# Overlap of the last group's attention tail with the first two output-projection slabs, with the mixed activations reloaded through in_lo and weight rounding moved one slab earlier

A Trainium2 kernel in raw Bass, reviewed for correctness before it was run.

## The reference

~~~python
import jax, jax.numpy as jnp
from jax import lax
import numpy as np
D_MODEL = 2048
BATCH = 1
SEQ = 512
DEPTH = 1
D_MIX = D_MODEL
HEAD_DIM = 64
RWKV_WIDTH = D_MIX // 2
FOX_WIDTH = D_MIX - RWKV_WIDTH
RWKV_HEADS = RWKV_WIDTH // HEAD_DIM
FOX_HEADS = FOX_WIDTH // HEAD_DIM
DECAY_LORA = max(32, int(round(1.8 * D_MODEL ** 0.5 / 32)) * 32)
ICLR_LORA = max(32, int(round(1.8 * D_MODEL ** 0.5 / 32)) * 32)
GATE_LORA = max(32, int(round(0.6 * D_MODEL ** 0.8 / 32)) * 32)
RWKV_COLS = 3 * RWKV_WIDTH + DECAY_LORA + ICLR_LORA + GATE_LORA
FOX_COLS = 3 * FOX_WIDTH + FOX_HEADS
N_IN = RWKV_COLS + FOX_COLS
D_FF = -(-(8 * D_MODEL) // (3 * 256)) * 256
PLE_DIM = 256
BLOCK_Q = 128
RMS_EPS = 1e-6
GN_EPS = 64e-5
kernel_name = "rwkv7_fox_hybrid_layer"
def rmsnorm(x, g, eps=RMS_EPS):
    xf = x.astype(jnp.float32)
    y = xf * lax.rsqrt(jnp.mean(xf * xf, axis=-1, keepdims=True) + eps)
    return (y * g.astype(jnp.float32)).astype(x.dtype)
def token_shift(u):
    return jnp.pad(u, ((0, 0), (1, 0), (0, 0)))[:, :-1]
def rwkv7_scan(r, w, k, v, kk, a):
    b, s, h, n = r.shape
    seq_first = lambda t: jnp.swapaxes(t, 0, 1)
    def step(state, inp):
        r_t, w_t, k_t, v_t, kk_t, a_t = inp
        sa = jnp.einsum('bhvk,bhk->bhv', state, -kk_t)
        state = (state * w_t[:, :, None, :]
                 + sa[..., None] * (kk_t * a_t)[:, :, None, :]
                 + v_t[..., None] * k_t[:, :, None, :])
        y_t = jnp.einsum('bhvk,bhk->bhv', state, r_t)
        return state, y_t
    state0 = jnp.zeros((b, h, n, n), jnp.float32)
    _, y = lax.scan(step, state0, tuple(seq_first(t) for t in (r, w, k, v, kk, a)))
    return seq_first(y)
def rwkv7_mix(u, mu, w0, w2, a0, a2, g2, k_k, k_a, r_k, lnx_g, lnx_b):
    b, s, _ = u.shape
    u = (u + (token_shift(u) - u) * mu).astype(jnp.float32)
    r, k, v, xw, xa, xg = jnp.split(
        u, np.cumsum([RWKV_WIDTH, RWKV_WIDTH, RWKV_WIDTH, DECAY_LORA, ICLR_LORA]).tolist(), axis=-1)
    w_log = -jax.nn.softplus(-(w0 + jnp.tanh(xw) @ w2)) - 0.5
    decay = jnp.exp(-jnp.exp(w_log))
    a = jax.nn.sigmoid(a0 + xa @ a2)
    g = jax.nn.sigmoid(xg) @ g2
    heads = lambda t: t.reshape(b, s, RWKV_HEADS, HEAD_DIM)
    kk = heads(k * k_k)
    kk = kk / jnp.maximum(jnp.linalg.norm(kk, axis=-1, keepdims=True), 1e-12)
    k = k * (1.0 + (a - 1.0) * k_a)
    rh, kh, vh = heads(r), heads(k), heads(v)
    y = rwkv7_scan(rh, heads(decay), kh, vh, kk, heads(a))
    mean = jnp.mean(y, axis=-1, keepdims=True)
    var = jnp.mean(jnp.square(y - mean), axis=-1, keepdims=True)
    y = ((y - mean) * lax.rsqrt(var + GN_EPS)).reshape(b, s, RWKV_WIDTH) * lnx_g + lnx_b
    bonus = jnp.sum(rh * kh * r_k, axis=-1, keepdims=True) * vh
    y = (y + bonus.reshape(b, s, RWKV_WIDTH)) * g
    return y
def fox_mix(u, q_norm_g, k_norm_g, fgate_b):
    b, s, _ = u.shape
    q, k, v, f_raw = jnp.split(u, [FOX_WIDTH, 2 * FOX_WIDTH, 3 * FOX_WIDTH], axis=-1)
    heads = lambda t: t.reshape(b, s, FOX_HEADS, HEAD_DIM).astype(jnp.float32)
    q = rmsnorm(heads(q), q_norm_g)
    k = rmsnorm(heads(k), k_norm_g)
    v = heads(v)
    log_f = jax.nn.log_sigmoid(f_raw.astype(jnp.float32) + fgate_b)
    c = jnp.cumsum(log_f, axis=1).transpose(0, 2, 1)
    scale = HEAD_DIM ** -0.5
    outs = []
    for blk in range(s // BLOCK_Q):
        s0, s1 = blk * BLOCK_Q, (blk + 1) * BLOCK_Q
        scores = jnp.einsum('bqhd,bkhd->bhqk', q[:, s0:s1], k[:, :s1]) * scale
        bias = c[:, :, s0:s1, None] - c[:, :, None, :s1]
        causal = jnp.arange(s1)[None, :] <= (s0 + jnp.arange(BLOCK_Q))[:, None]
        scores = jnp.where(causal, scores + bias, -jnp.inf)
        probs = jax.nn.softmax(scores, axis=-1)
        outs.append(jnp.einsum('bhqk,bkhd->bqhd', probs, v[:, :s1]))
    return jnp.concatenate(outs, axis=1).reshape(b, s, FOX_WIDTH)
def setup_inputs(seed: int = 0) -> dict:
    key = jax.random.key(seed)
    ks = jax.random.split(key, 32)
    nrm = lambda k, shape, sc: jax.random.normal(k, shape, jnp.float32) * sc
    uni = lambda k, shape, lo, hi: jax.random.uniform(k, shape, jnp.float32, lo, hi)
    L = DEPTH
    return {
        "x": nrm(ks[0], (BATCH, SEQ, D_MODEL), 1.0),
        "p": nrm(ks[1], (DEPTH, BATCH, SEQ, PLE_DIM), 1.0),
        "attn_norm_g": 1.0 + nrm(ks[2], (L, D_MODEL), 0.02),
        "w_in": nrm(ks[3], (L, D_MODEL, N_IN), D_MODEL ** -0.5),
        "shift_mu": uni(ks[4], (L, RWKV_COLS), 0.0, 1.0),
        "w0": uni(ks[5], (L, RWKV_WIDTH), -6.0, 1.0),
        "w2": nrm(ks[6], (L, DECAY_LORA, RWKV_WIDTH), 0.5 * DECAY_LORA ** -0.5),
        "a0": nrm(ks[7], (L, RWKV_WIDTH), 0.1),
        "a2": nrm(ks[8], (L, ICLR_LORA, RWKV_WIDTH), 0.5 * ICLR_LORA ** -0.5),
        "g2": nrm(ks[9], (L, GATE_LORA, RWKV_WIDTH), GATE_LORA ** -0.5),
        "k_k": 0.85 + nrm(ks[10], (L, RWKV_WIDTH), 0.05),
        "k_a": 1.0 + nrm(ks[11], (L, RWKV_WIDTH), 0.05),
        "r_k": nrm(ks[12], (L, RWKV_HEADS, HEAD_DIM), 0.1),
        "lnx_g": 1.0 + nrm(ks[13], (L, RWKV_WIDTH), 0.02),
        "lnx_b": nrm(ks[14], (L, RWKV_WIDTH), 0.02),
        "q_norm_g": 1.0 + nrm(ks[15], (L, HEAD_DIM), 0.02),
        "k_norm_g": 1.0 + nrm(ks[16], (L, HEAD_DIM), 0.02),
        "fgate_b": uni(ks[17], (L, FOX_HEADS), 1.0, 6.0),
        "w_out": nrm(ks[18], (L, D_MIX, D_MODEL), D_MIX ** -0.5),
        "ffn_norm_g": 1.0 + nrm(ks[19], (L, D_MODEL), 0.02),
        "w_gate": nrm(ks[20], (L, D_MODEL, D_FF), D_MODEL ** -0.5),
        "w_up": nrm(ks[21], (L, D_MODEL, D_FF), D_MODEL ** -0.5),
        "w_down": nrm(ks[22], (L, D_FF, D_MODEL), D_FF ** -0.5),
        "ple_proj": nrm(ks[23], (L, PLE_DIM, D_MODEL), PLE_DIM ** -0.5),
        "ple_norm_g": 1.0 + nrm(ks[24], (L, D_MODEL), 0.02),
        "ple_gate_norm_g": 1.0 + nrm(ks[25], (L, D_MODEL), 0.02),
        "ple_gate_w": nrm(ks[26], (L, D_MODEL, D_MODEL), D_MODEL ** -0.5),
        "ple_gate_b": nrm(ks[27], (L, D_MODEL), 0.02),
    }
def reference(x, p, attn_norm_g, w_in, shift_mu, w0, w2, a0, a2, g2, k_k, k_a, r_k,
              lnx_g, lnx_b, q_norm_g, k_norm_g, fgate_b, w_out, ffn_norm_g, w_gate,
              w_up, w_down, ple_proj, ple_norm_g, ple_gate_norm_g, ple_gate_w, ple_gate_b):
    h = x
    for i in range(DEPTH):
        u = rmsnorm(h, attn_norm_g[i]) @ w_in[i]
        u_rwkv, u_fox = u[..., :RWKV_COLS], u[..., RWKV_COLS:]
        y_rwkv = rwkv7_mix(u_rwkv, shift_mu[i], w0[i], w2[i], a0[i], a2[i], g2[i],
                           k_k[i], k_a[i], r_k[i], lnx_g[i], lnx_b[i])
        y_fox = fox_mix(u_fox, q_norm_g[i], k_norm_g[i], fgate_b[i])
        y = jnp.concatenate([y_rwkv, y_fox], axis=-1).astype(h.dtype)
        h = h + y @ w_out[i]
        hn = rmsnorm(h, ffn_norm_g[i])
        h = h + (jax.nn.silu(hn @ w_gate[i]) * (hn @ w_up[i])) @ w_down[i]
        e = rmsnorm(p[i] @ ple_proj[i], ple_norm_g[i])
        gate = jax.nn.sigmoid(rmsnorm(h, ple_gate_norm_g[i]) @ ple_gate_w[i] + ple_gate_b[i])
        h = h + gate * e
    return h
_drawn_inputs = setup_inputs
def setup_inputs(seed=0):
    import zlib
    import numpy as np
    out = dict(_drawn_inputs(seed))
    spreads = {}
    factors = {'attn_norm_g': 3.745,
     'w2': 6.316,
     'a0': 3.718,
     'k_k': 24.826,
     'k_a': 2.961,
     'lnx_g': 46.332,
     'lnx_b': 49.682,
     'q_norm_g': 8.0,
     'k_norm_g': 8.0,
     'ffn_norm_g': 4.532,
     'ple_norm_g': 56.64,
     'ple_gate_norm_g': 64.0,
     'ple_gate_b': 64.0}
    for name, (base, spread) in spreads.items():
        noise = np.random.default_rng([zlib.crc32(name.encode()), seed]).standard_normal(out[name].shape)
        drawn = base * np.exp(spread * noise) if base else spread * noise
        out[name] = __import__('jax').numpy.asarray(drawn.astype(out[name].dtype))
    for name, factor in factors.items():
        out[name] = (out[name] * factor).astype(out[name].dtype)
    return out
~~~

## The kernel before

This version passed the check below.

Parts that the change does not touch are left out, as marked.

~~~python
from contextlib import ExitStack
import math
import concourse.bass as bass
from concourse import mybir
F32 = mybir.dt.float32
F32R = mybir.dt.float32r
BF16 = mybir.dt.bfloat16
U32 = mybir.dt.uint32
ALU = mybir.AluOpType
ACT = mybir.ActivationFunctionType
AX = mybir.AxisListType
P = 128
SEQ = 512
D_MODEL = 2048
KT = D_MODEL // P
HALF = KT // 2
TT = SEQ // P
HD = 64
GROUPS = 4
GH = 4
LORA = 96
LORA_SLABS = 4
GROUP_SLABS = 12
IN_SLABS = LORA_SLABS + GROUPS * GROUP_SLABS
OUT_SLABS = D_MODEL // P
D_FF = 5632
CHUNKS = 4
CF = D_FF // P // CHUNKS
DOWN_HALVES = (6, CF - 6)
N_OUT = IN_SLABS
N_FFN = N_OUT + OUT_SLABS
CHUNK_SLABS = 2 * CF + OUT_SLABS
N_PROJ = N_FFN + CHUNKS * CHUNK_SLABS
PROJ_SLABS = 2
PROJ_TILES = 8
N_GATE = N_PROJ + PROJ_SLABS
TILE_GATE = N_PROJ + PROJ_SLABS * PROJ_TILES
LEVELS = 6
ROUND_AT, SUBTRACT_AT = ((0, 8), (0, 3)), ((0, 8), (2, 4))
ITEMS_START, ITEM_STEPS = 5, 5
PARTS = {"scores": 0, "exp": 1, "scale": 2, "turn": 7, "values": 9}
R0_STAGES, Y0_STAGES, U_STAGE, Y_STAGE, TURN_STAGE = (7, 9), (11, 13), 18, 19, 23
STAGES = 24
NORM_X, NORM_FFN, NORM_GATE, NORM_E = 1, 2, 3, 4
DECAY = math.exp(-0.5)
RMS_EPS, GN_EPS = 1e-6, 64e-5
C_ID, C_ONE, C_BLK, C_STRICT, C_INCL, C_LEVEL, C_COL = [P * i for i in (0, 1, 2, 3, 4, 5, 5 + LEVELS + 1)]
PAR = {}
# ... lines 49 to 51 left out
N_PAR = sum(w for _, w in PAR.values())
MU_K, MU_R, MU_V, K_K, K_A, R_K, W0, A0, LN_G, LN_B = range(10)
NG_PAR = 10
# ... lines 55 to 57 left out
def layer(nc, d):
    sems = {}
    def S(name):
        if name not in sems:
            sems[name] = nc.alloc_semaphore(name)
# ... lines 63 to 72 left out
    f32 = lambda name, shape: nc.dram_tensor(name, shape, F32)
# ... lines 74 to 161 left out
    LM = sb("LM", [P, 2, 2, 2, P])
    RM = sb("RM", [P, 2, 2, 2, P])
# ... lines 164 to 171 left out
    psum = [nc.alloc_psum_tensor(f"bank{i}", [P, SEQ], F32) for i in range(8)]
# ... lines 173 to 181 left out
    CB_RMS, CB_GN, CB_KK, CB_ZERO = range(4)
# ... lines 183 to 286 left out
    def pe_finish(pe, s, kt, gp):
# ... lines 288 to 290 left out
        if s == 0 and kt in (4, 6):
# ... lines 292 to 296 left out
            else:
                pe.wait_ge(S("y_rwkv_ready"), 2 * gp + 1)
            for k in range(2):
                last = nc.tensor.matmul(aux[:], g2_t[:, k, tok(ft)], sig_g[:, k, :], start=k == 0, stop=k == 1)
            last.then_inc(S("g_done"), 1)
    def attention_item(s, kt, part):
        st = KT * s + kt - ITEMS_START - PARTS[part]
        return st // ITEM_STEPS if st % ITEM_STEPS == 0 and 0 <= st < 4 * TT * ITEM_STEPS else None
    def pe_attention(pe, s, kt, gp):
        q = attention_item(s, kt, "scores")
        if q is not None:
# ... lines 308 to 321 left out
            nc.tensor.matmul(bank[:, tok(i)], id16[:, 0:P], id16[:, P:2 * P],
                             start=False, stop=True, skip_group_check=True).then_inc(S("scores_done"), 1)
        q = attention_item(s, kt, "turn")
        if q is not None:
# ... lines 326 to 337 left out
        if q is not None and q % TT == TT - 1:
# ... lines 339 to 343 left out
            if j == 2:
                pe.wait_ge(S("o_ready"), 2 * gp + 1)
            for kb in range(TT):
                last = nc.tensor.matmul(b7[hp(j), kb * P:SEQ], fv_tok[:, kb, j * HD:(j + 1) * HD],
# ... lines 348 to 360 left out
    def pe_recurrence(pe, s, kt, g):
# ... lines 362 to 383 left out
        if k == 3:
            pe.wait_ge(S("R_ready"), 2 * g + 2)
            pe.wait_ge(S("bk_tok_ready"), b + 1)
            grams(b6, R_t, tt, 0).then_inc(S("RM_done"), 1)
        if k == 4:
            if tt == 0 and later:
                pe.wait_ge(S("o_ready"), 2 * g)
            grams(b7, R_t, tt, 1).then_inc(S("RM_done"), 1)
        if k == 5:
            pe.wait_ge(S("TT0_ready"), b + 1)
# ... lines 394 to 473 left out
    def act_rwkv_prep(act, s, kt, g):
# ... lines 475 to 502 left out
        if kind == 2 and kt == 5:
            act.wait_ge(S("bonus_done"), f + 1)
            if not (isinstance(g, int) and g == 0):
                act.wait_ge(S("y_plus_bonus"), 2 * g)
            nc.scalar.activation(bonus[:, ft, :], aux[:], ACT.Copy).then_inc(S("bonus_ready"), 1)
        if s == 3 and kt == 5:
            act_values(act, g, 0)
# ... lines 510 to 517 left out
    def act_fox_prep(act, s, kt, g):
# ... lines 519 to 521 left out
        if 0 <= c < 4 and kt == 2:
            act.wait_ge(tile_evacuated, LORA_SLABS + GROUP_SLABS * g + s)
            nc.scalar.activation(t1[:], u_t[:, 1:SEQ + 1], ACT.Square).then_inc(S("fox_square_ready"), 1)
        if 0 <= c < 4 and kt == 5:
# ... lines 526 to 530 left out
        if c == 4 and kt == 5:
            act_fox_values(act, 2 * g, 0)
    def act_finish(act, s, kt, gp):
        if s == 0 and kt == 2:
            act_fox_values(act, 2 * gp + 1, 1)
    def act_attention(act, s, kt, gp):
        q = attention_item(s, kt, "exp")
        if q is not None:
# ... lines 539 to 555 left out
    def act_recurrence(act, s, kt, g):
# ... lines 557 to 559 left out
        if k == 0:
            act.wait_ge(S("bk_turned"), b + 1)
            if tt > 0:
                act.wait_ge(S("state_step_done"), 3 * g + tt)
            nc.scalar.activation(bk_tok[:], v4(b6), ACT.Copy).then_inc(S("bk_tok_ready"), 1)
        if k == 5:
            act.wait_ge(S("T0_done"), b + 1)
            nc.scalar.activation(T_inv[:], v4(b3), ACT.Copy).then_inc(S("T_ready"), 1)
        if 6 <= k < 6 + 2 * LEVELS and (k - 6) % 2 == 0:
            m = (k - 6) // 2 + 1
            act.wait_ge(S("X_done"), LEVELS * b + m)
            nc.scalar.activation(X_t[:], v4(b4), ACT.Copy).then_inc(S("X_ready"), 1)
        if k == R0_STAGES[1]:
            act.wait_ge(S("R0_done"), b + 1)
            nc.scalar.activation(R0_t[:], b7[:, 0:GH * HD], ACT.Copy).then_inc(S("R0_ready"), 1)
        if k == U_STAGE:
            act.wait_ge(S("U_done"), b + 1)
            nc.scalar.activation(U_t[:], b7[:, GH * HD:2 * GH * HD], ACT.Copy).then_inc(S("U_ready"), 1)
        if k == Y_STAGE:
            act.wait_ge(S("y_stats_ready"), b + 1)
# ... lines 580 to 587 left out
    def evacuate(dve, n, par2):
        dve.wait_ge(weights_used, 2 * n + 2)
        return nc.vector.tensor_tensor(u_t[:, 1:SEQ + 1], psum[par2][:], rstd_x[:], ALU.mult)
    def dve_arrival_rwkv(dve, s, g):
# ... lines 592 to 598 left out
        if s == 1 and not (isinstance(g, int) and g == 0):
            dve.wait_ge(S("fox_v_turned"), 2 * g)
        evacuate(dve, n, (s - 1) % 2).then_inc(tile_evacuated, 1)
        if kind == 1:
            dve.wait_ge(S("K_ready"), f + 1)
        if kind == 2:
            dve.wait_ge(S("bonus_done"), f + 1)
        dve.wait_ge(tile_evacuated, n + 1)
        nc.vector.tensor_tensor(t1[:], u_t[:, 0:SEQ], u_t[:, 1:SEQ + 1], ALU.subtract).then_inc(S("shift_ready"), 1)
        if s == 1:
            dve.wait_ge(S("g_par_landed"), 16 * (g + 1))
# ... lines 610 to 616 left out
        if kind == 1:
            if ft == 0 and not (isinstance(g, int) and g == 0):
                dve.wait_ge(S("y_rwkv_stored"), 32 * g)
            nc.vector.scalar_tensor_tensor(out=R_t[:, ft, :], in0=t1[:], scalar=gp_col(MU_R),
                                           in1=u_t[:, 1:SEQ + 1], op0=ALU.mult, op1=ALU.add
# ... lines 622 to 625 left out
            dve.wait_ge(S("rk_ready"), f + 1)
            nc.vector.tensor_tensor(R_t[:, ft, :], R_t[:, ft, :], d_t[:], ALU.mult).then_inc(S("R_ready"), 1)
        if kind == 2:
            nc.vector.scalar_tensor_tensor(out=t2[:], in0=t1[:], scalar=gp_col(MU_V), in1=u_t[:, 1:SEQ + 1],
# ... lines 630 to 677 left out
    def dve_arrival_fox(dve, s, g):
# ... lines 679 to 683 left out
        if c == 5:
            dve.wait_ge(S("fox_v_turned"), 2 * g + 1)
        evacuate(dve, n, (s - 1) % 2).then_inc(tile_evacuated, 1)
    def dve_fox_prep(dve, s, kt, g):
        c = s - 7
        if 0 <= c < 4 and kt == 6:
# ... lines 690 to 695 left out
            ins.then_inc(S("fox_qk_ready"), 1)
    def dve_finish(dve, s, kt, gp):
        if s == 0 and kt in (4, 6):
            ft = (kt - 4) // 2
            dve.wait_ge(S("g_done"), 2 * gp + ft + 1)
            dve.wait_ge(S("y_plus_bonus"), 2 * gp + ft + 1)
            nc.vector.tensor_tensor(R_t[:, ft, :], R_t[:, ft, :], aux[:], ALU.mult).then_inc(S("y_rwkv_ready"), 1)
    def dve_attention(dve, s, kt, gp):
        q = attention_item(s, kt, "scores")
        if q is not None:
# ... lines 706 to 714 left out
        if q is not None and q % (2 * TT) == 2 * TT - 1:
            j = q // TT
            dve.wait_ge(S("pv_done"), 4 * gp + j + 1)
            if j == 1:
                dve.wait_ge(S("o_stored"), 32 * gp + 1)
            nc.vector.tensor_copy(o_t[:, j // 2, :], b7[:]).then_inc(S("o_ready"), 1)
    def dve_recurrence(dve, s, kt, g):
        tt, k = stage_of(s, kt)
# ... lines 723 to 784 left out
    def pool_rwkv_prep(pool, s, kt, g):
        if s % 3 == 0 and kt == 11:
            pool.wait_ge(S("d_ready"), 2 * g + s // 3 + 1)
            nc.gpsimd.tensor_tensor(sg_t[:], d_t[:], sg_t[:], ALU.subtract).then_inc(S("d_prev_ready"), 1)
    def pool_finish(pool, s, kt, gp):
        if s == 0 and kt in (3, 5):
# ... lines 791 to 815 left out
    def dve_arrival_lora(dve, m):
# ... lines 817 to 820 left out
        if m == 3:
            dve.wait_ge(S("lora_mixed"), 2)
        evacuate(dve, m, m % 2).then_inc(tile_evacuated, 1)
        dve.wait_ge(S("shift_ready"), m + 1)
        if m == 2:
# ... lines 826 to 832 left out
        if m == 0:
# ... lines 834 to 841 left out
            nc.vector.scalar_tensor_tensor(out=cf[fs, 1, :], in0=cf[fs, 0, :], scalar=0.0, in1=cf[fs, 1, :],
                                           op0=ALU.min, op1=ALU.subtract).then_inc(S("forget_step"), 1)
            dve.wait_ge(S("forget_step"), 3)
            for tt in range(TT):
# ... lines 846 to 864 left out
    def pool_arrival_lora(pool, m):
        pool.wait_ge(tile_evacuated, m + 1)
        nc.gpsimd.tensor_tensor(t1[:], u_t[:, 0:SEQ], u_t[:, 1:SEQ + 1], ALU.subtract).then_inc(S("shift_ready"), 1)
    def hn_steps(gain):
        def on_act(act, o, tile, idx, norm):
            act.wait_ge(tile_evacuated, tile + 1)
            nc.scalar.activation(hn_hi[:, o, :], h_t[:, o, :], ACT.Copy, scale=gain_of(gain)[:, o_col(o)]
                                 ).then_inc(S("hn_hi_ready"), 1)
            act.wait_ge(S("h_summed"), idx + norm)
            own_wait(act)
            nc.scalar.activation(sq_s[:], h_t[:, o, :], ACT.Square).then_inc(S("h_squared"), 1)
        def on_dve(dve, o, idx):
            dve.wait_ge(S("hn_hi_ready"), idx + 1)
# ... lines 878 to 882 left out
            nc.gpsimd.tensor_tensor(acc_h[:], acc_h[:], sq_s[:], ALU.add).then_inc(S("h_summed"), 1)
        return on_act, on_dve, on_pool
    def o_col(o):
        return slice(o, o + 1) if isinstance(o, int) else bass.ds(o, 1)
    ffn_norm, gate_norm = hn_steps("ffn_g"), hn_steps("gate_g")
    gate_slab_cols = (HALF * P, HALF * P)
    down_cols = tuple(k * P for k in DOWN_HALVES)
    def pairs(eng, count, body):
        with eng.Fori(0, count - 1) as i:
            body(i, False)
        body(count - 1, True)
    def group_loop(eng, group):
        group(0, None)
        with eng.Fori(0, GROUPS - 1) as i:
            group(i + 1, i)
    slab_of = lambda g, s: LORA_SLABS + GROUP_SLABS * g + s
    ffn_base = lambda c: N_FFN + CHUNK_SLABS * c
    down_base = lambda c: N_FFN + CHUNK_SLABS * c + 2 * CF
    with nc.Block() as block:
        @block.sync
        def _(sp):
            sp.dma_start(par[:], d["params"]).then_inc(S("par_landed"), 16)
            x_quarter = lambda i: d["xT"][4 * i:4 * i + 4].rearrange("k p t -> p k t")
            for i in range(4):
                if i < 2:
                    sp.dma_start(raw[:, i, :], d["w_mix"][0][:, i * HALF * P:(i + 1) * HALF * P]
                                 ).then_inc(raw_landed[i], 16)
                sp.dma_start(x_raw[:, 4 * i:4 * i + 4, :], x_quarter(i)).then_inc(S(f"input_landed_{i}"), 16)
            load_slab(sp, 1, d["w_mix"][1])
            sp.dma_start(ones[:], d["consts"][:, C_ONE:C_ONE + P]).then_inc(S("ones_landed"), 16)
            sp.dma_start(ccol[:], d["consts"][:, C_COL:C_COL + 8]).then_inc(S("ones_landed"), 16)
            sp.dma_start(consts[:], d["consts"]).then_inc(S("consts_landed"), 16)
            sp.dma_start(id16[:], d["id16"]).then_inc(S("consts_landed"), 16)
            def load_params(g):
                sp.dma_start(g_par[:], d["g_params"][g]).then_inc(S("g_par_landed"), 16)
            def load_lora(g):
                for i, w in enumerate(("w2", "a2")):
                    sp.dma_start(w2a2[0:LORA, i, :], d[w][g]).then_inc(S("g_weights_landed"), 16)
            sp.wait_ge(S("in_ready"), KT)
            sp.wait_ge(S("x_summed_pool"), KT // 2)
            sp.wait_ge(S("x_summed_dve"), KT // 2)
            load_params(0)
            load_lora(0)
            for n in range(LORA_SLABS):
                load_slab(sp, n + 2, d["w_mix"][n + 2])
                if n == 1:
                    sp.wait_ge(S("c_ready"), 1)
                    for i in range(2):
                        sp.dma_start(c_dram[i], cf[LORA:LORA + 16, i, :]).then_inc(S("c_stored"), 16)
            def store_rwkv(gp):
                sp.wait_ge(S("y_rwkv_ready"), 2 * gp + 2)
                for ft in range(2):
                    sp.dma_start(y_dram[2 * gp + ft], R_t[:, ft, :]).then_inc(S("y_rwkv_stored"), 16)
            def store_fox(gp):
                sp.wait_ge(S("o_ready"), 2 * gp + 2)
                for pr in range(2):
                    sp.dma_start(y_dram[2 * GROUPS + 2 * gp + pr], o_t[:, pr, :]).then_inc(S("o_stored"), 16)
            def group(g, gp):
                for s in range(GROUP_SLABS):
                    if s == 0 and gp is not None:
# ... lines 943 to 945 left out
                        load_params(g)
                    load_slab(sp, slab_of(g, s) + 2, d["w_mix"][slab_of(g, s) + 2])
                    if gp is not None:
                        if s == 1:
                            store_rwkv(gp)
                        if s == 6:
                            store_fox(gp)
                    if s == 6:
                        sp.dma_start(g2_t[:], d["g2"][g]).then_inc(S("g2_landed"), 16)
                        sp.wait_ge(S("c_stored"), 32)
                        sp.wait_ge(S("aug_ones_ready"), 2)
                        cg = bass.ds(GH * g, GH) if gp is not None else slice(0, GH)
                        sp.dma_start(q_aug[HD + 1:HD + 2, :, :], c_dram[0:1, cg, :]).then_inc(S("c_rows_landed"), 16)
                        sp.dma_start(k_aug[HD:HD + 1, :, :], c_dram[1:2, cg, :]).then_inc(S("c_rows_landed"), 16)
            group_loop(sp, group)
            store_rwkv(GROUPS - 1)
            store_fox(GROUPS - 1)
            sp.wait_ge(S("y_rwkv_stored"), 32 * GROUPS)
            sp.wait_ge(S("o_stored"), 32 * GROUPS + 1)
            for i in range(4):
                sp.dma_start(h_t[:, 4 * i:4 * i + 4, :], y_dram[4 * i:4 * i + 4].rearrange("k p t -> p k t")
                             ).then_inc(S(f"input_landed_{i}"), 16)
            for i in range(4):
                sp.wait_ge(S("in_ready"), KT + 4 * i + 4)
                sp.dma_start(h_t[:, 4 * i:4 * i + 4, :], x_quarter(i)).then_inc(S(f"input_landed_{i}"), 16)
            with sp.Fori(0, OUT_SLABS - 2) as o:
                load_slab(sp, N_OUT + 2 + o, d["w_mix"][N_OUT + 2 + o])
            with sp.Fori(0, 2) as i:
                load_slab(sp, N_FFN + i, d["w_gu"][i])
            sp.wait_ge(weights_used, 2 * N_FFN)
            sp.dma_start(p_raw[:], d["pT"]).then_inc(S("p_landed"), 16)
            with sp.Fori(2, 2 * CF) as i:
                load_slab(sp, N_FFN + i, d["w_gu"][i])
            with sp.Fori(0, OUT_SLABS) as o:
                load_slab(sp, down_base(0) + o, d["w_down"][o], down_cols)
            with sp.Fori(1, CHUNKS) as c:
                with sp.Fori(0, 2 * CF) as i:
                    load_slab(sp, ffn_base(c) + i, d["w_gu"][2 * CF * c + i])
                with sp.Fori(0, OUT_SLABS) as o:
                    load_slab(sp, down_base(c) + o, d["w_down"][OUT_SLABS * c + o], down_cols)
            for u in range(PROJ_SLABS):
# ... lines 987 to 990 left out
        def _(pe):
            for n in range(LORA_SLABS):
                multiply_slab(pe, n, n % 2, in_hi, in_lo,
                              input_ready=(lambda kt: pe.wait_ge(S("in_ready"), kt + 1)) if n == 0 else None)
                if n == 1:
                    pe.wait_ge(S("consts_landed"), 32)
# ... lines 997 to 1001 left out
                                                skip_group_check=True)
                    last.then_inc(S("norm_summed"), 1)
            def group(g, gp):
                for s in range(GROUP_SLABS):
                    def side(kt):
                        if s < 6:
                            if gp is not None:
                                pe_attention(pe, s, kt, gp)
                                pe_finish(pe, s, kt, gp)
                            pe_rwkv_prep(pe, s, kt, g)
                        else:
                            pe_fox_prep(pe, s, kt, g)
                            pe_recurrence(pe, s, kt, g)
                    multiply_slab(pe, slab_of(g, s), s % 2, in_hi, in_lo, side=side)
            group_loop(pe, group)
            for s in range(6):
                for kt in range(KT):
                    pe_attention(pe, s, kt, GROUPS - 1)
                    pe_finish(pe, s, kt, GROUPS - 1)
            out_slab_waits = lambda kt: pe.wait_ge(S("in_ready"), KT + kt + 1)
            for j in range(2):
                multiply_slab(pe, N_OUT + j, j, in_hi, in_lo, input_ready=out_slab_waits if j == 0 else None)
            with pe.Fori(1, OUT_SLABS // 2) as i:
                for j in range(2):
                    multiply_slab(pe, N_OUT + 2 * i + j, j, in_hi, in_lo)
            def gate_up_pair(c, i, first):
                for j in range(2):
                    def side(kt):
                        if first and j == 0:
                            pe.wait_ge(S("hn_ready"), kt + 1)
                        if first and j == 0 and kt == 15:
                            pe.wait_ge(S("h_summed"), KT + 1)
                            nc.tensor.matmul(aux[:], ones[:], acc_h[:], start=True, stop=True,
                                             skip_group_check=True).then_inc(S("norm_summed"), 1)
                    multiply_slab(pe, ffn_base(c) + 2 * i + j, j, hn_hi, hn_lo, side=side)
            def down(c):
                with pe.Fori(0, OUT_SLABS // 2) as i:
# ... lines 1039 to 1054 left out
            for u in range(PROJ_SLABS):
                for r in range(PROJ_TILES):
                    tile = N_PROJ + PROJ_TILES * u + r
                    pe.wait_ge(tile_evacuated, tile - 1)
                    if r % 4 == 0:
                        pe.wait_ge(lo_ready, 2 * (N_PROJ + u) + r // 4 + 1)
                    for k in range(2):
                        last = three_products(psum[tile % 2][:], ring_slots(u % 2, r // 4), ((r % 4) * 2 + k) * P,
                                              p_hi[:, k, :], p_lo[:, k, :], k == 0, k == 1)
                    last.then_inc(weights_used if r % 4 == 3 else S("proj_done"), 1)
                if u == 0:
                    pe.wait_ge(S("h_summed"), 2 * KT + 2)
                    pe.wait_ge(S("norm_ready"), NORM_FFN)
                    nc.tensor.matmul(aux[:], ones[:], acc_h[:], start=True, stop=True).then_inc(S("norm_summed"), 1)
            def gate_slab(o, j, first):
                def side(kt):
                    if first and kt == 15:
                        pe.wait_ge(S("e_summed"), KT)
                        pe.wait_ge(S("norm_ready"), NORM_GATE)
                        nc.tensor.matmul(aux[:], ones[:], acc_e[:], start=True, stop=True,
                                         skip_group_check=True).then_inc(S("norm_summed"), 1)
                after(pe, tile_evacuated, TILE_GATE + o - 1)
                multiply_slab(pe, N_GATE + o, j, hn_hi, hn_lo, side=side)
# ... lines 1078 to 1084 left out
        def _(act):
            act.wait_ge(S("par_landed"), 16)
            nc.scalar.activation(scratch[mybir.EngineType.Activation][:, 0:2], par[:, 0:2], ACT.Copy)
            for kt in range(KT):
                if kt % 4 == 0 and kt < 8:
                    round_slab(act, 0, 0, halves=(kt // 4,))
                act.wait_ge(S(f"input_landed_{kt // 4}"), 16)
                nc.scalar.activation(in_hi[:, kt, :], x_raw[:, kt, :], ACT.Copy, scale=gain_of("attn_g")[:, kt:kt + 1]
                                     ).then_inc(S("in_hi_ready"), 1)
            round_slab(act, 1, 1)
            for kt in range(KT):
# ... lines 1096 to 1112 left out
                for s in range(GROUP_SLABS):
                    if s == 0 and gp is None:
                        act_arrival_lora(act, LORA_SLABS - 1)
                    for kt in range(KT):
                        if kt in ROUND_AT[s < 6]:
                            round_slab(act, slab_of(g, s) + 1, (s + 1) % 2, halves=(ROUND_AT[s < 6].index(kt),))
                        if s < 6:
                            if gp is not None:
                                act_attention(act, s, kt, gp)
                                act_finish(act, s, kt, gp)
                            act_rwkv_prep(act, s, kt, g)
                        else:
                            act_fox_prep(act, s, kt, g)
                            act_recurrence(act, s, kt, g)
            group_loop(act, group)
            for s in range(6):
                for kt in range(KT):
                    act_attention(act, s, kt, GROUPS - 1)
                    act_finish(act, s, kt, GROUPS - 1)
            for kt in range(KT):
                act.wait_ge(S(f"input_landed_{kt // 4}"), 32)
                nc.scalar.activation(in_hi[:, kt, :], h_t[:, kt, :], ACT.Copy).then_inc(S("in_hi_ready"), 1)
            def out_pair(i, last):
                for j in range(2):
                    n = N_OUT + 2 * i + j
                    round_slab(act, n + 1, (j + 1) % 2)
                    ffn_norm[0](act, 2 * i + j, n, 2 * i + j, 1)
            pairs(act, OUT_SLABS // 2, out_pair)
            rstd(rstd_h, NORM_FFN)
            def gate_up_pair(c, i, last):
                for j in range(2):
                    n = ffn_base(c) + 2 * i + j
                    round_slab(act, n + 1, (j + 1) % 2, down_cols if last and j == 1 else gate_slab_cols)
                    t = CF * c + i
                    if j == 0:
                        act.wait_ge(tile_evacuated, n + 1)
                        nc.scalar.activation(silu_s[:], gate_s[:], ACT.Silu).then_inc(S("silu_ready"), 1)
                    else:
                        act.wait_ge(S("act_product_ready"), t + 1)
                        nc.scalar.activation(act_hi[:, i, :], up_s[:], ACT.Copy).then_inc(S("act_hi_ready"), 1)
            def down_pair(c, i, last, final):
                for j in range(2):
# ... lines 1155 to 1160 left out
            for k in range(2):
                nc.scalar.activation(p_hi[:, k, :], p_raw[:, k, :], ACT.Copy).then_inc(S("p_hi_ready"), 1)
            with act.Fori(0, CHUNKS - 1) as c:
                pairs(act, CF, lambda i, last: gate_up_pair(c, i, last))
# ... lines 1165 to 1167 left out
            for u in range(PROJ_SLABS):
                round_slab(act, N_PROJ + u + 1, (u + 1) % 2)
                for r in range(PROJ_TILES):
                    t = PROJ_TILES * u + r
                    act.wait_ge(tile_evacuated, N_PROJ + t + 1)
                    after(act, S("e_summed"), t - 1)
                    nc.scalar.activation(sq_e[:, t % 2, :], e_t[:, t, :], ACT.Square).then_inc(S("e_squared"), 1)
                if u == 0:
                    rstd(rstd_h, NORM_GATE)
            def gate_slot(o, j, last):
                if not last:
                    round_slab(act, N_GATE + o + 1, (j + 1) % 2)
                if isinstance(o, int) and o == 0:
                    rstd(rstd_e, NORM_E)
                act.wait_ge(tile_evacuated, TILE_GATE + o + 1)
                nc.scalar.activation(silu_s[:], gate_s[:], ACT.Sigmoid, bias=gain_of("gate_b")[:, o_col(o)]
                                     ).then_inc(S("gate_ready"), 1)
# ... lines 1185 to 1192 left out
        def _(dve):
            dve.wait_ge(S("par_landed"), 16)
            for kt in range(KT):
                if kt % 4 == 0 and kt < 8:
                    subtract_slab(dve, 0, 0, halves=(kt // 4,))
                dve.wait_ge(S("in_hi_ready"), kt + 1)
                nc.vector.scalar_tensor_tensor(out=in_lo[:, kt, :], in0=x_raw[:, kt, :],
                                               scalar=gain_of("attn_g")[:, kt:kt + 1],
                                               in1=in_hi[:, kt, :].bitcast(F32), op0=ALU.mult, op1=ALU.subtract
                                               ).then_inc(S("in_ready"), 1)
            subtract_slab(dve, 1, 1)
            nc.vector.memset(scratch[mybir.EngineType.DVE][:, 0:1], 0.0).then_inc(S("o_stored"), 1)
            nc.vector.memset(acc_x[:, 0, :], 0.0).then_inc(S("acc_cleared"), 1)
            dve.wait_ge(S("acc_cleared"), 1)
# ... lines 1207 to 1230 left out
                        dve_arrival_fox(dve, s, g)
                    for kt in range(KT):
                        if kt in SUBTRACT_AT[s < 6]:
                            subtract_slab(dve, slab_of(g, s) + 1, (s + 1) % 2,
                                          halves=(SUBTRACT_AT[s < 6].index(kt),))
                        if s < 6:
                            if gp is not None:
                                dve_attention(dve, s, kt, gp)
                                dve_finish(dve, s, kt, gp)
                            dve_rwkv_prep(dve, s, kt, g)
                        else:
                            dve_fox_prep(dve, s, kt, g)
                            dve_recurrence(dve, s, kt, g)
            group_loop(dve, group)
            dve_arrival_fox(dve, GROUP_SLABS, GROUPS - 1)
            for s in range(6):
                for kt in range(KT):
                    dve_attention(dve, s, kt, GROUPS - 1)
                    dve_finish(dve, s, kt, GROUPS - 1)
            for kt in range(KT):
                dve.wait_ge(S("in_hi_ready"), KT + kt + 1)
                nc.vector.tensor_tensor(in_lo[:, kt, :], h_t[:, kt, :], in_hi[:, kt, :].bitcast(F32), ALU.subtract
                                        ).then_inc(S("in_ready"), 1)
            def add_to_residual(o, n, j):
                dve.wait_ge(weights_used, 2 * n + 2)
                nc.vector.tensor_tensor(h_t[:, o, :], h_t[:, o, :], psum[j][:], ALU.add).then_inc(tile_evacuated, 1)
            for i in range(4):
                dve.wait_ge(S(f"input_landed_{i}"), 48)
            def out_pair(i, last):
                for j in range(2):
                    o, n = 2 * i + j, N_OUT + 2 * i + j
                    subtract_slab(dve, n + 1, (j + 1) % 2)
                    add_to_residual(o, n, j)
                    ffn_norm[1](dve, o, o)
            pairs(dve, OUT_SLABS // 2, out_pair)
            dve.wait_ge(S("norm_ready"), NORM_FFN)
            def gate_up_pair(c, i, last):
                for j in range(2):
                    n = ffn_base(c) + 2 * i + j
                    subtract_slab(dve, n + 1, (j + 1) % 2, down_cols if last and j == 1 else gate_slab_cols)
                    t = CF * c + i
                    dve.wait_ge(weights_used, 2 * n + 2)
                    if j == 0:
                        nc.vector.tensor_tensor(gate_s[:], psum[0][:], rstd_h[:], ALU.mult
                                                ).then_inc(tile_evacuated, 1)
                    else:
                        dve.wait_ge(S("low_part_ready"), 2 + t)
                        nc.vector.tensor_tensor(up_s[:], psum[1][:], rstd_h[:], ALU.mult
                                                ).then_inc(tile_evacuated, 1)
                        dve.wait_ge(tile_evacuated, n + 1)
                        dve.wait_ge(S("silu_ready"), t + 1)
                        nc.vector.tensor_tensor(up_s[:], up_s[:], silu_s[:], ALU.mult
# ... lines 1283 to 1302 left out
            for u in range(PROJ_SLABS):
                subtract_slab(dve, N_PROJ + u + 1, (u + 1) % 2)
                for r in range(PROJ_TILES):
                    t = PROJ_TILES * u + r
                    if r % 4 == 3:
                        dve.wait_ge(weights_used, 2 * (N_PROJ + u) + r // 4 + 1)
                    else:
                        dve.wait_ge(S("proj_done"), 3 * (t // 4) + t % 4 + 1)
                    nc.vector.tensor_copy(e_t[:, t, :], psum[(N_PROJ + t) % 2][:]).then_inc(tile_evacuated, 1)
            def gate_slot(o, j, last):
                n = N_GATE + o
# ... lines 1314 to 1320 left out
                nc.vector.scalar_tensor_tensor(out=up_s[:], in0=e_t[:, o, :], scalar=gain_of("ple_g")[:, o_col(o)],
                                               in1=rstd_e[:], op0=ALU.mult, op1=ALU.mult).then_inc(S("e_ready"), 1)
                dve.wait_ge(weights_used, 2 * n + 2)
                nc.vector.tensor_tensor(gate_s[:], psum[j][:], rstd_h[:], ALU.mult
                                        ).then_inc(tile_evacuated, 1)
                dve.wait_ge(S("gate_ready"), o + 1)
                dve.wait_ge(S("e_ready"), o + 1)
                nc.vector.tensor_tensor(up_s[:], up_s[:], silu_s[:], ALU.mult).then_inc(S("gated"), 1)
                dve.wait_ge(S("gated"), o + 1)
                nc.vector.tensor_tensor(h_t[:, o, :], h_t[:, o, :], up_s[:], ALU.add).then_inc(S("out_ready"), 1)
            gate_slot(0, 0, False)
            gate_slot(1, 1, False)
# ... lines 1333 to 1338 left out
        def _(pool):
# ... lines 1340 to 1342 left out
            for i in range(KT // 2):
                pool.wait_ge(S("x_squared_odd"), i + 1)
                after(pool, S("x_summed_pool"), i)
                nc.gpsimd.tensor_tensor(acc_x[:, 1, :], acc_x[:, 1, :], sqx[:, 2 * (i % 2) + 1, :], ALU.add
                                        ).then_inc(S("x_summed_pool"), 1)
            pool.wait_ge(S("in_ready"), KT)
            pool.wait_ge(S("x_summed_dve"), KT // 2)
            pool.wait_ge(S("x_summed_pool"), KT // 2)
# ... lines 1351 to 1362 left out
                        if gp is None:
                            pool_arrival_lora(pool, LORA_SLABS - 1)
                    for kt in range(KT):
                        if s < 6:
                            if gp is not None:
                                pool_attention(pool, s, kt, gp)
                                pool_finish(pool, s, kt, gp)
                            pool_rwkv_prep(pool, s, kt, g)
                        else:
                            pool_recurrence(pool, s, kt, g)
            group_loop(pool, group)
            for s in range(6):
                for kt in range(KT):
                    pool_attention(pool, s, kt, GROUPS - 1)
                    pool_finish(pool, s, kt, GROUPS - 1)
            pool.wait_ge(S("y_rwkv_stored"), 32 * GROUPS)
            pool.wait_ge(S("o_stored"), 32 * GROUPS + 1)
            nc.gpsimd.memset(acc_h[:], 0.0).then_inc(S("h_summed"), 1)
            def sum_squares(first):
                with pool.Fori(0, KT) as o:
                    ffn_norm[2](pool, first + o)
            sum_squares(0)
            pool.wait_ge(S("norm_summed"), NORM_FFN)
            nc.gpsimd.memset(acc_h[:], 0.0).then_inc(S("h_summed"), 1)
            sum_squares(KT)
            pool.wait_ge(weights_used, 2 * N_PROJ)
            nc.gpsimd.memset(acc_e[:], 0.0).then_inc(S("sums_cleared"), 1)
            pool.wait_ge(S("sums_cleared"), 2)
            for o in range(KT):
                pool.wait_ge(S("e_squared"), o + 1)
                after(pool, S("e_summed"), o)
                nc.gpsimd.tensor_tensor(acc_e[:], acc_e[:], sq_e[:, o % 2, :], ALU.add).then_inc(S("e_summed"), 1)
            with pool.Fori(0, OUT_SLABS) as o:
                pool.wait_ge(S("out_ready"), o + 1)
                pool.dma_start(d["out"][o], h_t[:, o, :]).then_inc(S("out_stored"), 16)
            pool.wait_ge(S("out_stored"), 16 * OUT_SLABS)
def tiles(w):
    k, n = w.shape
# ... lines 1401 to 1403 left out
def kernel(x, p, attn_norm_g, w_in, shift_mu, w0, w2, a0, a2, g2, k_k, k_a, r_k, lnx_g, lnx_b, q_norm_g,
# ... lines 1405 to 1409 left out
    A = lambda v: np.asarray(v)[0]
    wi, mu = A(w_in), A(shift_mu)
    RW = 1024
# ... lines 1413 to 1465 left out
    d = {k: nc.dram_tensor(k, v.shape, mybir.dt.from_np(v.dtype), kind="ExternalInput").ap()
         for k, v in arrays.items()}
    d["out"] = nc.dram_tensor("out", [KT, P, SEQ], F32, kind="ExternalOutput").ap()
# ... lines 1469 to 1472 left out
~~~

## The change

After the group loop the kernel used to finish the last group's attention, store it, and only then reload all sixteen y tiles and start the output projection. The new version starts output slabs N_OUT and N_OUT+1 during that tail. Tiles from earlier groups are loaded into in_lo and split in place into in_hi and in_lo, while the last group's four tiles are taken straight from R_t and o_t. Slab N_OUT+1 is rounded in the tail, so the output loop rounds two slabs ahead, and the load of slab 2 is also issued earlier at the start.

~~~diff
--- before.py
+++ after.py
@@ -894,8 +894,20 @@
     def group_loop(eng, group):
         group(0, None)
         with eng.Fori(0, GROUPS - 1) as i:
             group(i + 1, i)
+    TAIL_TILES = [*range(6), *range(8, 14), 6, 7, 14, 15]
+    cut_step = lambda i: 12 + 3 * i + 6 * (i == KT - 2) if i < KT - 1 else KT * 6
+    cut_at = {cut_step(i): i for i in range(KT)}
+    multiplied_at = {cut_step(i) + 5: i for i in range(KT - 1)}
+    fox_tiles = KT - 2
+    def tail_source(kt):
+        if kt in (6, 7):
+            return R_t[:, kt - 6, :]
+        return o_t[:, kt - fox_tiles, :] if kt >= fox_tiles else in_lo[:, kt, :].bitcast(F32)
+    def tail_steps(each):
+        for st in range(6 * KT + 1):
+            each(st, st // KT, st % KT)
     slab_of = lambda g, s: LORA_SLABS + GROUP_SLABS * g + s
     ffn_base = lambda c: N_FFN + CHUNK_SLABS * c
     down_base = lambda c: N_FFN + CHUNK_SLABS * c + 2 * CF
     with nc.Block() as block:
@@ -917,15 +929,17 @@
                 sp.dma_start(g_par[:], d["g_params"][g]).then_inc(S("g_par_landed"), 16)
             def load_lora(g):
                 for i, w in enumerate(("w2", "a2")):
                     sp.dma_start(w2a2[0:LORA, i, :], d[w][g]).then_inc(S("g_weights_landed"), 16)
+            load_slab(sp, 2, d["w_mix"][2])
             sp.wait_ge(S("in_ready"), KT)
             sp.wait_ge(S("x_summed_pool"), KT // 2)
             sp.wait_ge(S("x_summed_dve"), KT // 2)
             load_params(0)
             load_lora(0)
             for n in range(LORA_SLABS):
-                load_slab(sp, n + 2, d["w_mix"][n + 2])
+                if n > 0:
+                    load_slab(sp, n + 2, d["w_mix"][n + 2])
                 if n == 1:
                     sp.wait_ge(S("c_ready"), 1)
                     for i in range(2):
                         sp.dma_start(c_dram[i], cf[LORA:LORA + 16, i, :]).then_inc(S("c_stored"), 16)
@@ -957,19 +971,20 @@
                         cg = bass.ds(GH * g, GH) if gp is not None else slice(0, GH)
                         sp.dma_start(q_aug[HD + 1:HD + 2, :, :], c_dram[0:1, cg, :]).then_inc(S("c_rows_landed"), 16)
                         sp.dma_start(k_aug[HD:HD + 1, :, :], c_dram[1:2, cg, :]).then_inc(S("c_rows_landed"), 16)
             group_loop(sp, group)
-            store_rwkv(GROUPS - 1)
-            store_fox(GROUPS - 1)
-            sp.wait_ge(S("y_rwkv_stored"), 32 * GROUPS)
-            sp.wait_ge(S("o_stored"), 32 * GROUPS + 1)
+            sp.wait_ge(weights_used, 2 * N_OUT)
+            sp.wait_ge(S("y_rwkv_stored"), 32 * (GROUPS - 1))
+            sp.wait_ge(S("o_stored"), 32 * (GROUPS - 1) + 1)
             for i in range(4):
-                sp.dma_start(h_t[:, 4 * i:4 * i + 4, :], y_dram[4 * i:4 * i + 4].rearrange("k p t -> p k t")
-                             ).then_inc(S(f"input_landed_{i}"), 16)
+                kt = TAIL_TILES[3 * i]
+                sp.dma_start(in_lo[:, kt:kt + 3, :].bitcast(F32), y_dram[kt:kt + 3].rearrange("k p t -> p k t")
+                             ).then_inc(S(f"y_landed_{i}"), 16)
+            load_slab(sp, N_OUT + 2, d["w_mix"][N_OUT + 2])
+            sp.wait_ge(S("in_ready"), 2 * KT)
             for i in range(4):
-                sp.wait_ge(S("in_ready"), KT + 4 * i + 4)
                 sp.dma_start(h_t[:, 4 * i:4 * i + 4, :], x_quarter(i)).then_inc(S(f"input_landed_{i}"), 16)
-            with sp.Fori(0, OUT_SLABS - 2) as o:
+            with sp.Fori(1, OUT_SLABS - 2) as o:
                 load_slab(sp, N_OUT + 2 + o, d["w_mix"][N_OUT + 2 + o])
             with sp.Fori(0, 2) as i:
                 load_slab(sp, N_FFN + i, d["w_gu"][i])
             sp.wait_ge(weights_used, 2 * N_FFN)
@@ -1013,15 +1028,31 @@
                             pe_fox_prep(pe, s, kt, g)
                             pe_recurrence(pe, s, kt, g)
                     multiply_slab(pe, slab_of(g, s), s % 2, in_hi, in_lo, side=side)
             group_loop(pe, group)
-            for s in range(6):
-                for kt in range(KT):
-                    pe_attention(pe, s, kt, GROUPS - 1)
-                    pe_finish(pe, s, kt, GROUPS - 1)
-            out_slab_waits = lambda kt: pe.wait_ge(S("in_ready"), KT + kt + 1)
+            def tail(st, s, kt):
+                pe_attention(pe, s, kt, GROUPS - 1)
+                pe_finish(pe, s, kt, GROUPS - 1)
+                if st in multiplied_at:
+                    i = multiplied_at[st]
+                    if i == 0:
+                        pe.wait_ge(tile_evacuated, N_OUT)
+                        pe.wait_ge(lo_ready, 2 * N_OUT + 4)
+                    pe.wait_ge(S("in_ready"), KT + i + 1)
+                    k = TAIL_TILES[i]
+                    for j in range(2):
+                        three_products(psum[j][:], ring_slots(j, k // HALF), k % HALF * P, in_hi[:, k, :],
+                                       in_lo[:, k, :], i == 0, False)
+            tail_steps(tail)
+            pe.wait_ge(S("in_ready"), 2 * KT)
             for j in range(2):
-                multiply_slab(pe, N_OUT + j, j, in_hi, in_lo, input_ready=out_slab_waits if j == 0 else None)
+                s, k = ring_slots(j, 1), KT - 1
+                w_h, w_l = (w[:, s, k % HALF * P:(k % HALF + 1) * P] for w in (w_hi, w_lo))
+                nc.tensor.matmul(psum[j][:], w_h, in_hi[:, k, :], start=False, stop=False, skip_group_check=True)
+                nc.tensor.matmul(psum[j][:], w_h, in_lo[:, k, :], start=False, stop=False, skip_group_check=True
+                                 ).then_inc(weights_used, 1)
+                nc.tensor.matmul(psum[j][:], w_l, in_hi[:, k, :], start=False, stop=True, skip_group_check=True
+                                 ).then_inc(weights_used, 1)
             with pe.Fori(1, OUT_SLABS // 2) as i:
                 for j in range(2):
                     multiply_slab(pe, N_OUT + 2 * i + j, j, in_hi, in_lo)
             def gate_up_pair(c, i, first):
@@ -1124,19 +1155,31 @@
                         else:
                             act_fox_prep(act, s, kt, g)
                             act_recurrence(act, s, kt, g)
             group_loop(act, group)
-            for s in range(6):
-                for kt in range(KT):
-                    act_attention(act, s, kt, GROUPS - 1)
-                    act_finish(act, s, kt, GROUPS - 1)
-            for kt in range(KT):
-                act.wait_ge(S(f"input_landed_{kt // 4}"), 32)
-                nc.scalar.activation(in_hi[:, kt, :], h_t[:, kt, :], ACT.Copy).then_inc(S("in_hi_ready"), 1)
+            def tail(st, s, kt):
+                act_attention(act, s, kt, GROUPS - 1)
+                act_finish(act, s, kt, GROUPS - 1)
+                if st in (1, 3):
+                    round_slab(act, N_OUT + 1, 1, halves=(st // 2,))
+                if st in cut_at:
+                    i = cut_at[st]
+                    k = TAIL_TILES[i]
+                    if i < 12:
+                        act.wait_ge(S(f"y_landed_{i // 3}"), 16)
+                    elif k < HALF:
+                        act.wait_ge(S("y_rwkv_ready"), 2 * GROUPS)
+                    else:
+                        act.wait_ge(S("o_ready"), 2 * (GROUPS - 1) + k - fox_tiles + 1)
+                    if i == 0:
+                        act.wait_ge(weights_used, 2 * N_OUT)
+                    nc.scalar.activation(in_hi[:, k, :], tail_source(k), ACT.Copy).then_inc(S("in_hi_ready"), 1)
+            tail_steps(tail)
             def out_pair(i, last):
                 for j in range(2):
                     n = N_OUT + 2 * i + j
-                    round_slab(act, n + 1, (j + 1) % 2)
+                    if not (last and j == 1):
+                        round_slab(act, n + 2, j)
                     ffn_norm[0](act, 2 * i + j, n, 2 * i + j, 1)
             pairs(act, OUT_SLABS // 2, out_pair)
             rstd(rstd_h, NORM_FFN)
             def gate_up_pair(c, i, last):
@@ -1242,28 +1285,37 @@
                             dve_fox_prep(dve, s, kt, g)
                             dve_recurrence(dve, s, kt, g)
             group_loop(dve, group)
             dve_arrival_fox(dve, GROUP_SLABS, GROUPS - 1)
-            for s in range(6):
-                for kt in range(KT):
-                    dve_attention(dve, s, kt, GROUPS - 1)
-                    dve_finish(dve, s, kt, GROUPS - 1)
-            for kt in range(KT):
-                dve.wait_ge(S("in_hi_ready"), KT + kt + 1)
-                nc.vector.tensor_tensor(in_lo[:, kt, :], h_t[:, kt, :], in_hi[:, kt, :].bitcast(F32), ALU.subtract
-                                        ).then_inc(S("in_ready"), 1)
+            def tail(st, s, kt):
+                dve_attention(dve, s, kt, GROUPS - 1)
+                dve_finish(dve, s, kt, GROUPS - 1)
+                if st in (2, 4):
+                    subtract_slab(dve, N_OUT + 1, 1, halves=(st // 2 - 1,))
+                if st in cut_at:
+                    i = cut_at[st]
+                    k = TAIL_TILES[i]
+                    dve.wait_ge(S("in_hi_ready"), KT + i + 1)
+                    nc.vector.tensor_tensor(in_lo[:, k, :], tail_source(k), in_hi[:, k, :].bitcast(F32), ALU.subtract
+                                            ).then_inc(S("in_ready"), 1)
+            tail_steps(tail)
             def add_to_residual(o, n, j):
                 dve.wait_ge(weights_used, 2 * n + 2)
                 nc.vector.tensor_tensor(h_t[:, o, :], h_t[:, o, :], psum[j][:], ALU.add).then_inc(tile_evacuated, 1)
-            for i in range(4):
-                dve.wait_ge(S(f"input_landed_{i}"), 48)
             def out_pair(i, last):
                 for j in range(2):
                     o, n = 2 * i + j, N_OUT + 2 * i + j
-                    subtract_slab(dve, n + 1, (j + 1) % 2)
+                    if not (last and j == 1):
+                        subtract_slab(dve, n + 2, j)
                     add_to_residual(o, n, j)
                     ffn_norm[1](dve, o, o)
-            pairs(dve, OUT_SLABS // 2, out_pair)
+            dve.wait_ge(S("input_landed_0"), 32)
+            out_pair(0, False)
+            for i in range(1, 4):
+                dve.wait_ge(S(f"input_landed_{i}"), 32)
+            with dve.Fori(1, OUT_SLABS // 2 - 1) as i:
+                out_pair(i, False)
+            out_pair(OUT_SLABS // 2 - 1, True)
             dve.wait_ge(S("norm_ready"), NORM_FFN)
             def gate_up_pair(c, i, last):
                 for j in range(2):
                     n = ffn_base(c) + 2 * i + j
@@ -1374,10 +1426,9 @@
             for s in range(6):
                 for kt in range(KT):
                     pool_attention(pool, s, kt, GROUPS - 1)
                     pool_finish(pool, s, kt, GROUPS - 1)
-            pool.wait_ge(S("y_rwkv_stored"), 32 * GROUPS)
-            pool.wait_ge(S("o_stored"), 32 * GROUPS + 1)
+            pool.wait_ge(S("in_ready"), 2 * KT)
             nc.gpsimd.memset(acc_h[:], 0.0).then_inc(S("h_summed"), 1)
             def sum_squares(first):
                 with pool.Fori(0, KT) as o:
                     ffn_norm[2](pool, first + o)
~~~

## The check

The check is the build for the chip, then a run in the instruction-level simulator with its race detector on. The run must end, and the outputs must be finite and agree with the reference within bounds. The ways it can end:

A. it passes
B. a data race: two accesses to the same memory (SBUF, PSUM or DRAM) that nothing orders, a PSUM bank conflict among them
C. a semaphore race: a wait that different increments can meet, or an increment or clear that is not ordered with a wait and can change what the wait sees
D. deadlock or hang: instructions wait on each other for ever, whether the build finds the cycle, the simulator stops, or the run times out
E. NaN or inf turns up in an output or on the way
F. wrong values: finite, but they differ from the reference by more than the check allows
G. a read of memory that was never written or still holds another tile's data, or an access out of bounds
H. the build refuses the kernel: no space, an operand or instruction that the hardware rules do not allow, or a check of the builder such as low-precision accumulation
I. the chip stops the program with an error

## The review, before the run

**Step tables.** `cut_step` gives 12, 15, …, 51 for i=0..13, then 60 and 96. `multiplied_at` gives 17, …, 56 and 65, with no collisions. `tail_steps` runs 0..96, so the helpers see one new step, s=6, kt=0. There `attention_item` computes 91, 90, 89, 84 and 82 for the five parts. All fail `st < 4 * TT * ITEM_STEPS` = 80, and the visible finish helpers test `s == 0`. Nothing extra is emitted.

**in_lo reuse.** The DMA into in_lo follows `sp.wait_ge(weights_used, 2 * N_OUT)`, which is 104, so every input-slab matmul is finished. The source tiles are 0–2, 3–5, 8–10 and 11–13, which groups 0..2 wrote. Stores add 32 per group, so 96 and 97 (with the DVE memset's 1) are exact totals. ACT waits `y_landed_{i // 3}`. DVE waits `in_hi_ready` KT+i+1 before its in-place subtract, and PE waits `in_ready` KT+i+1. Each tile is ordered DMA, ACT, DVE, PE.

**in_hi reuse.** ACT waits `weights_used` 104 at i=0, before its first overwrite.

**Last group's tiles.** Tiles 6 and 7 are R_t[:,0] and R_t[:,1] after `y_rwkv_ready` 8. Tiles 14 and 15 are o_t[:,0] and o_t[:,1] after `o_ready` 7 and 8. This matches the layout in store_rwkv and store_fox. The remaining `o_stored` wait in dve_attention for gp=3 is 97, still reached without the removed stores.

**PSUM.** Attention already runs beside both slab banks inside the group loop, so psum[0] and psum[1] are free of it. PE waits `tile_evacuated` 52 before the first start. Both banks hold one long group each, started only at i=0. Residual adds wait 2·N_OUT+2 and 2·N_OUT+4.

**Weight ring.** The tail waits `lo_ready` 2·N_OUT+4; DVE supplies the last two at steps 2 and 4. Each slab still adds two to weights_used, both on tile 15. At the first of the two, tiles 0–7 are finished, so half 0 may be overwritten. Matmuls complete in program order, as the Trainium skill page "TensorE: Matmul & The Clock Gate" states. `round_slab(act, n + 2, j)` covers N_OUT+2 through N_FFN, and n+2 has parity j. Loads cover N_OUT+2 once, then N_OUT+3..N_OUT+15.

**Deadlock.** PE at step t+5 waits for DVE step t, which needs PE attention only up to t. DVE step t waits for ACT step t. The o_t[:,0] copy should fall near step 49, before the cut at 60. In the output loop ACT rounds n+2 after slab n is used, and slab n+1 was rounded a trip earlier, so there is no cycle. A hidden ACT wait on a later DVE step would break this; the visible parts show none.

**h_t and acc_h.** `in_ready` 32 follows the last reads of R_t and o_t, and the end of attention through `o_ready` 8. Both the x reload and the Pool memset wait for it. input_landed reaches 32, matching the DVE waits. Quarter 0 alone suffices for out_pair(0), which touches tiles 0 and 1.

**Early load of slab 2.** Raw already held earlier slabs at that point. The load can only wait on rounding or subtracting that does not need g_par, so no cycle appears.

**Dtypes and numerics.** The DMA and the reads use `.bitcast(F32)`, so the HWDGE copy does not cast; the page "DMA: Bandwidth & Descriptors" ties casts to SWDGE. DVE rewrites each tile through the in_lo view before PE reads it. The split is the earlier one, and only the summation order of tiles changes.

**Least trusted place.** In_lo is now written by a plain F32 DMA although the matmul reads it in its own dtype. A build check that looks at every writer of an operand could object, although the last writer is DVE. The hidden bodies of `round_slab`, `load_slab` and `ring_slots` come next.

Chances: A 0.76, B 0.05, C 0.02, D 0.06, E 0.01, F 0.03, G 0.01, H 0.05, I 0.01.

Forecast: A

## The result

The version passed the check.

## An earlier try

An earlier version of this change failed with a data race:

~~~text
RaceCondition: Single-core race (core 0)
READ(h_t_73) without proper synchronization with prior op WRITE(h_t_73) that updates input_landed_0 to 32, but this READ only waited on input_landed_0 >= 16. The prior op is SDMA packets on HWDGE queue of SP (qSPDynamicHW) engines 0,1,2,3,4,5,6,7,8,9,10,11,12,13,14,15 (#161 on engine 0).
Prior Instruction I-526 :  SP DMACopy wait:S[in_ready]>=32 out=[dt.float32@h_t_73_set:[[8192, 128], [512, 4], [1, 512]]] in=[dt.float32@xT_set:[[512, 128], [65536, 4], [1, 512]]] queue=qSPDynamicHW mode=Copy oob_is_err=True cce_op=AluOpType.bypass single_packet=False ant_dge_precooked=True  update:S[input_landed_0]+=16
Current Instruction I-8651 : DVE TensorTensor out=[dt.float32@h_t_73_set:R[DVE_tmp_8656][[8192, 128], [1, 512]]] in=[dt.float32@h_t_73_set:R[DVE_tmp_8656][[8192, 128], [1, 512]], dt.float32@bank0_set:[[512, 128], [1, 512]]] op=AluOpType.add  update:S[tile_evacuated]++1
~~~

From that version to this one:

~~~diff
--- before.py
+++ after.py
@@ -1300,23 +1300,27 @@
             tail_steps(tail)
             def add_to_residual(o, n, j):
                 dve.wait_ge(weights_used, 2 * n + 2)
                 nc.vector.tensor_tensor(h_t[:, o, :], h_t[:, o, :], psum[j][:], ALU.add).then_inc(tile_evacuated, 1)
             def out_pair(i, last):
                 for j in range(2):
                     o, n = 2 * i + j, N_OUT + 2 * i + j
                     if not (last and j == 1):
                         subtract_slab(dve, n + 2, j)
-                    if isinstance(o, int) and o == 0:
-                        dve.wait_ge(S("input_landed_0"), 32)
                     add_to_residual(o, n, j)
                     ffn_norm[1](dve, o, o)
-            pairs(dve, OUT_SLABS // 2, out_pair)
+            dve.wait_ge(S("input_landed_0"), 32)
+            out_pair(0, False)
+            for i in range(1, 4):
+                dve.wait_ge(S(f"input_landed_{i}"), 32)
+            with dve.Fori(1, OUT_SLABS // 2 - 1) as i:
+                out_pair(i, False)
+            out_pair(OUT_SLABS // 2 - 1, True)
             dve.wait_ge(S("norm_ready"), NORM_FFN)
             def gate_up_pair(c, i, last):
                 for j in range(2):
                     n = ffn_base(c) + 2 * i + j
                     subtract_slab(dve, n + 1, (j + 1) % 2, down_cols if last and j == 1 else gate_slab_cols)
                     t = CF * c + i
                     dve.wait_ge(weights_used, 2 * n + 2)
                     if j == 0:
                         nc.vector.tensor_tensor(gate_s[:], psum[0][:], rstd_h[:], ALU.mult
~~~

## Which parts matter

Each of these was run through the same check:

- the change without its part at lines 961 to 1023 (from `store_rwkv(GROUPS - 1)`) of the kernel before: deadlocked ("DeadlockException: Deadlock detected! / simulate(): machine quiescent with 29 timeline(s) still parked — deadlock: /   core 0 I-4017: parked on SemWait { wait: SyncWait { sync_type: semaphore, id: 181, ant_name: Some("probs_normed"), wait_mode: sem_ge_imm, wait_value: Some(51), wait_reg: None }, receive_overhead_ns: 12 }")
- the change without its part at lines 1128 to 1138 (from `for s in range(6):`) of the kernel before: deadlocked ("DeadlockException: Deadlock detected! / simulate(): machine quiescent with 31 timeline(s) still parked — deadlock: /   core 0 I-3993: parked on DeviceAcquire { device: Engine { engine: PE, component: WAIT_STAGE }, role: OTHER, parts: DeviceParts { mask: 65535, mode: 0 } }")
- the change without its part at lines 1246 to 1258 (from `for s in range(6):`) of the kernel before: deadlocked ("DeadlockException: Deadlock detected! / simulate(): machine quiescent with 29 timeline(s) still parked — deadlock: /   core 0 I-4011: parked on SemWait { wait: SyncWait { sync_type: semaphore, id: 103, ant_name: Some("lo_ready"), wait_mode: sem_ge_imm, wait_value: Some(108), wait_reg: None }, receive_overhead_ns: 12 }")

## Why

The version passed. Four other runs show which orderings the pass rests on.

**Reload of h_t against the residual add.** SP raises `input_landed_0` to 16 with the first x load and to 32 with the reload, which it issues after `sp.wait_ge(S("in_ready"), 2 * KT)`. DVE must therefore wait for 32 before `add_to_residual` reads h_t.

The earlier try placed that wait under `if isinstance(o, int) and o == 0`. Its body was called by `pairs`, which runs `eng.Fori(0, count - 1)` and then calls the body with the integer 7. In the Fori body `o` is a loop value. In the last call `o` is 14 or 15. The wait was therefore emitted nowhere.

The tool reported that the read "only waited on input_landed_0 >= 16", with h_t addressed through a DVE register, so the reader was the Fori body. The passing version emits `dve.wait_ge(S("input_landed_0"), 32)` in straight code before `out_pair(0, False)`. It then waits for quarters 1 to 3 and only then enters `dve.Fori(1, OUT_SLABS // 2 - 1)`. The pairs are 0, then 1 to 6, then 7.

**SP and PE, left out together (lines 961 to 1023).** On ACT, the wait for `y_landed_0` stands at step 12. The exp of the last group's third item stands later, at 5 + 1 + 2·5 = 16. The old SP code never increments `y_landed_0`, so ACT stays at step 12.

The printed waiter needs `probs_normed` 51. Three finished groups of 16 items give 48, and the third item would give 51 if each item counts once. The lines that increment this semaphore are left out.

**ACT left out (lines 1128 to 1138).** The order on each engine is:
- The old ACT code waits for `input_landed` 32 before its first tail split increments `in_hi_ready`.
- DVE waits for `in_hi_ready` 17 before its first tail increment of `in_ready`.
- SP waits for `in_ready` 32 before the reload that makes `input_landed` 32.

So ACT waits for SP, SP for DVE and DVE for ACT. The message names no semaphore here, so an earlier stop is possible: DVE may already stop at step 2, since the old ACT code rounds slab N_OUT+1 in `out_pair`, after its tail.

**DVE left out (lines 1246 to 1258).** On PE, `pe.wait_ge(lo_ready, 2 * N_OUT + 4)` stands at step 17, and 2·52 + 4 is 108, the printed value. The subtraction of slab N_OUT+1 was supplied by `subtract_slab(dve, N_OUT + 1, 1, ...)` at steps 2 and 4. Without it nothing on DVE handles that slab, because the new `out_pair` starts at n + 2. Later slabs' subtractions would raise the same counter, but they stand behind the old DVE waits for `input_landed` 48, and the new SP raises these to 32. So the count PE needs is not reached.

**in_lo reused in place.** `sp.wait_ge(weights_used, 2 * N_OUT)` holds the y load until the input slabs are multiplied. After that, `y_landed`, `in_hi_ready` and `in_ready` pass each tile from DMA to ACT, DVE and PE. Dropping the first wait could let the DMA overwrite in_lo under a matmul (not run).

**Weight slots.** The two `weights_used` increments on tile 15 follow every use of the high parts and then every use of the low parts. All tiles of half 0 were issued earlier. Either reading of the count, by half or by part, is safe.

**What is not settled.** The early load of slab 2, the new Pool wait and the step spacing of `cut_step` were not run without. The bodies of `round_slab`, `load_slab` and `ring_slots` are left out above.

## On a chip

The pass covers the build, simulated order and values; no run on a chip is shown, so neither real overlap nor any gain in time is established. The Trainium skill page "PSUM — Partial Sum Buffer" says the chip does not guard accumulation groups and that collisions in one bank and quadrant raise an error, so the long groups now open in banks 0 and 1 during attention rest on the code's waits. Whether the chip treats an in_lo tile first filled by a plain F32 DMA as the simulator does rests on nothing shown.

## The review in hindsight

The forecast was right. The deciding steps were the per-tile order DMA, ACT, DVE, PE through in_lo, the `lo_ready` count supplied at steps 2 and 4, and the statement that "PE at step t+5 waits for DVE step t". Of the runs with parts left out, the one without DVE's part stops on one of these links: `lo_ready` 108, which the review had tied to those two steps. The other two messages name none of them.

One check was thin. "input_landed reaches 32, matching the DVE waits" compares numbers only. It does not say that the wait is really emitted before the first pair, which is what the earlier try got wrong. The code answers it: the wait and `out_pair(0, False)` stand outside `dve.Fori(1, OUT_SLABS // 2 - 1)`.

The place given least trust, the F32 DMA into in_lo, passed the build. The h_t reload, cleared in four sentences, was where the earlier try raced.

The review also read the first `weights_used` increment as freeing half 0. The printed projection loop fits that meaning: it raises `weights_used` at r = 3, after the last use of half 0. The matmul order is safe under the other reading too.

## What to carry to other kernels

When a wait is guarded by a Python test on the loop index, check that some call passes an integer that satisfies it; a device-side loop can pass a loop value, and a test that asks for an integer then emits no wait in that loop. When a buffer is reloaded under a semaphore used before, check that the consumer waits for the new total and not only for the first load's count. When a stage moves from a loop into an earlier tail, find the instruction that supplies each count in the new place: with one engine's share left out, the awaited count was not reached and the kernel hung.
